# Final-norm sum-of-squares accumulation, float32r decode attention with stacked high/low rows, and a new order for GLA steps, state loads and adaLN weight streaming

A Trainium2 kernel in Tile, reviewed for correctness before it was run.

## The reference

~~~python
import jax, jax.numpy as jnp
from jax import lax
import numpy as np
D_MODEL = 2048
BATCH = 1
SEQ = 256
DEPTH = 1
DEC_BATCH = 8
DEC_SEQ = 8
PAST_LEN = 2048
PAGE_SIZE = 128
N_HEADS = 4
D_QK = D_MODEL // 2
D_V = D_MODEL
DK_HEAD = D_QK // N_HEADS
DV_HEAD = D_V // N_HEADS
GATE_RANK = 16
GATE_NORMALIZER = 16
CHUNK = 16
D_POOL = D_MODEL // 2
POOL_GROUPS = 4
POOL_WINDOWS = (2, 4, 8, 16)
POOL_BUF = 15
POOL_IN_G = D_POOL // POOL_GROUPS
POOL_OUT_G = D_MODEL // POOL_GROUPS
N_IN = 2 * D_QK + 2 * D_V + D_POOL + 2 * D_MODEL + GATE_RANK
D_FF = ((8 * D_MODEL + 3 * 256 - 1) // (3 * 256)) * 256
EPS = 1e-6
kernel_name = "gla_pool_hybrid_adaln_decode_step"
def _rmsnorm(x, g):
    xf = x.astype(jnp.float32)
    y = xf * lax.rsqrt(jnp.mean(xf * xf, axis=-1, keepdims=True) + EPS)
    return (y * g.astype(jnp.float32)).astype(x.dtype)
def _gla(q, k, v, loga, s0):
    B, L, H, _ = q.shape
    n = -(-L // CHUNK)
    pad = n * CHUNK - L
    def prep(a):
        a = jnp.pad(a.astype(jnp.float32), ((0, 0), (0, pad), (0, 0), (0, 0)))
        return a.reshape(B, n, CHUNK, H, a.shape[-1]).transpose(1, 0, 3, 2, 4)
    q, k, v, loga = prep(q), prep(k), prep(v), prep(loga)
    b = jnp.cumsum(loga, axis=3)
    b_last = b[:, :, :, -1:, :]
    qe = q * jnp.exp(b)
    ke = k * jnp.exp(-b)
    kd = k * jnp.exp(b_last - b)
    decay = jnp.exp(b_last[:, :, :, 0, :])
    mask = jnp.tril(jnp.ones((CHUNK, CHUNK), dtype=bool))
    att = jnp.where(mask, jnp.einsum('nbhcd,nbhsd->nbhcs', qe, ke), 0.0)
    o_intra = jnp.einsum('nbhcs,nbhse->nbhce', att, v)
    def step(s, inp):
        qe_n, kd_n, v_n, dec_n = inp
        o = jnp.einsum('bhcd,bhde->bhce', qe_n, s)
        s = dec_n[..., None] * s + jnp.einsum('bhcd,bhce->bhde', kd_n, v_n)
        return s, o
    s_fin, o_inter = lax.scan(step, s0.astype(jnp.float32), (qe, kd, v, decay))
    o = (o_intra + o_inter).transpose(1, 0, 3, 2, 4).reshape(B, n * CHUNK, H, DV_HEAD)[:, :L]
    return o, s_fin
def _pool(u_ext, pos0, w_pool, pool_scale):
    B, T, _ = u_ext.shape
    L = T - POOL_BUF
    uf = u_ext.astype(jnp.float32).reshape(B, T, POOL_GROUPS, POOL_IN_G)
    cs = jnp.concatenate([jnp.zeros((B, 1, POOL_GROUPS, POOL_IN_G), jnp.float32),
                          jnp.cumsum(uf, axis=1)], axis=1)
    end = cs[:, POOL_BUF + 1:]
    u_new = uf[:, POOL_BUF:]
    pos = pos0 + jnp.arange(L)
    outs = []
    for g, w in enumerate(POOL_WINDOWS):
        start = cs[:, POOL_BUF + 1 - w: POOL_BUF + 1 - w + L, g]
        cnt = jnp.minimum(pos + 1, w).astype(jnp.float32)[None, :, None]
        outs.append((end[:, :, g] - start) / cnt - u_new[:, :, g])
    d = jnp.stack(outs, axis=2).astype(u_ext.dtype)
    y = jnp.einsum('blgi,gio->blgo', d, w_pool).reshape(B, L, D_MODEL)
    return y * pool_scale
def _layer(x, c, s0, buf0, pos0, w_ada, b_ada, norm1_g, w_in, w_a2, b_a, gla_norm_g,
           w_pool, pool_scale, w_o, norm2_g, w_gu, w_down):
    B, L, _ = x.shape
    mod = jax.nn.silu(c) @ w_ada + b_ada
    sh1, sc1, g1, sh2, sc2, g2 = [m[:, None, :] for m in jnp.split(mod, 6, axis=-1)]
    h = _rmsnorm(x, norm1_g) * (1 + sc1) + sh1
    p = h @ w_in
    sizes = [D_QK, D_QK, D_V, D_V, D_POOL, D_MODEL, D_MODEL]
    idx = [int(i) for i in np.cumsum(sizes)]
    q, k, v, og, u, ga, gb, alr = jnp.split(p, idx, axis=-1)
    gk = alr @ w_a2 + b_a
    loga = jax.nn.log_sigmoid(gk.astype(jnp.float32)) / GATE_NORMALIZER
    q = q.reshape(B, L, N_HEADS, DK_HEAD) * (DK_HEAD ** -0.5)
    k = k.reshape(B, L, N_HEADS, DK_HEAD)
    v = v.reshape(B, L, N_HEADS, DV_HEAD)
    o, s_new = _gla(q, k, v, loga.reshape(B, L, N_HEADS, DK_HEAD), s0)
    o = _rmsnorm(o, gla_norm_g).reshape(B, L, D_V).astype(x.dtype)
    y_a = o * jax.nn.silu(og)
    u_ext = jnp.concatenate([buf0.astype(u.dtype), u], axis=1)
    y_b = _pool(u_ext, pos0, w_pool, pool_scale)
    buf_new = u_ext[:, -POOL_BUF:]
    merged = jax.nn.sigmoid(ga) * y_a + jax.nn.sigmoid(gb) * y_b
    x = x + g1 * (merged @ w_o)
    h2 = _rmsnorm(x, norm2_g) * (1 + sc2) + sh2
    gate, up = jnp.split(h2 @ w_gu, 2, axis=-1)
    x = x + g2 * ((jax.nn.silu(gate) * up) @ w_down)
    return x, s_new, buf_new
def setup_inputs(seed: int = 0) -> dict:
    key = jax.random.key(seed)
    ks = jax.random.split(key, 24)
    f32 = jnp.float32
    nrm = lambda k, s, sc: jax.random.normal(k, s, f32) * sc
    return {
        "x_prompt": nrm(ks[0], (BATCH, SEQ, D_MODEL), 1.0),
        "x_sample": nrm(ks[1], (DEC_BATCH, DEC_SEQ, D_MODEL), 1.0),
        "state_gla": nrm(ks[2], (DEPTH, DEC_BATCH, N_HEADS, DK_HEAD, DV_HEAD), 1.0),
        "state_pool": nrm(ks[3], (DEPTH, DEC_BATCH, POOL_BUF, D_POOL), 1.0),
        "c_prompt": nrm(ks[4], (BATCH, D_MODEL), 1.0),
        "c_sample": nrm(ks[5], (DEC_BATCH, D_MODEL), 1.0),
        "w_ada": nrm(ks[6], (DEPTH, D_MODEL, 6 * D_MODEL), 0.5 * D_MODEL ** -0.5),
        "b_ada": nrm(ks[7], (DEPTH, 6 * D_MODEL), 0.02),
        "norm1_g": 1.0 + nrm(ks[8], (DEPTH, D_MODEL), 0.1),
        "w_in": nrm(ks[9], (DEPTH, D_MODEL, N_IN), D_MODEL ** -0.5),
        "w_a2": nrm(ks[10], (DEPTH, GATE_RANK, D_QK), GATE_RANK ** -0.5),
        "b_a": nrm(ks[11], (DEPTH, D_QK), 0.1),
        "gla_norm_g": 1.0 + nrm(ks[12], (DEPTH, DV_HEAD), 0.1),
        "w_pool": nrm(ks[13], (DEPTH, POOL_GROUPS, POOL_IN_G, POOL_OUT_G), POOL_IN_G ** -0.5),
        "pool_scale": 1.0 + nrm(ks[14], (DEPTH, D_MODEL), 0.1),
        "w_o": nrm(ks[15], (DEPTH, D_MODEL, D_MODEL), D_MODEL ** -0.5),
        "norm2_g": 1.0 + nrm(ks[16], (DEPTH, D_MODEL), 0.1),
        "w_gu": nrm(ks[17], (DEPTH, D_MODEL, 2 * D_FF), D_MODEL ** -0.5),
        "w_down": nrm(ks[18], (DEPTH, D_FF, D_MODEL), D_FF ** -0.5),
        "final_norm_g": 1.0 + nrm(ks[19], (D_MODEL,), 0.1),
    }
def reference(x_prompt, x_sample, state_gla, state_pool, c_prompt, c_sample,
              w_ada, b_ada, norm1_g, w_in, w_a2, b_a, gla_norm_g, w_pool, pool_scale,
              w_o, norm2_g, w_gu, w_down, final_norm_g):
    xp, xs = x_prompt, x_sample
    gla_p, pool_p, gla_s, pool_s = [], [], [], []
    for l in range(DEPTH):
        lw = (w_ada[l], b_ada[l], norm1_g[l], w_in[l], w_a2[l], b_a[l], gla_norm_g[l],
              w_pool[l], pool_scale[l], w_o[l], norm2_g[l], w_gu[l], w_down[l])
        s0_p = jnp.zeros((BATCH, N_HEADS, DK_HEAD, DV_HEAD), jnp.float32)
        buf0_p = jnp.zeros((BATCH, POOL_BUF, D_POOL), xp.dtype)
        xp, s_p, b_p = _layer(xp, c_prompt, s0_p, buf0_p, 0, *lw)
        xs, s_s, b_s = _layer(xs, c_sample, state_gla[l], state_pool[l], PAST_LEN, *lw)
        gla_p.append(s_p)
        pool_p.append(b_p)
        gla_s.append(s_s)
        pool_s.append(b_s)
    y_prompt = _rmsnorm(xp, final_norm_g)
    y_sample = _rmsnorm(xs, final_norm_g)
    return (y_prompt, y_sample, jnp.stack(gla_p), jnp.stack(pool_p), jnp.stack(gla_s), jnp.stack(pool_s))
_drawn_inputs = setup_inputs
def setup_inputs(seed=0):
    import zlib
    import numpy as np
    out = dict(_drawn_inputs(seed))
    spreads = {}
    factors = {'gla_norm_g': 5.246, 'pool_scale': 3.734}
    for name, (base, spread) in spreads.items():
        noise = np.random.default_rng([zlib.crc32(name.encode()), seed]).standard_normal(out[name].shape)
        drawn = base * np.exp(spread * noise) if base else spread * noise
        out[name] = __import__('jax').numpy.asarray(drawn.astype(out[name].dtype))
    for name, factor in factors.items():
        out[name] = (out[name] * factor).astype(out[name].dtype)
    return out
~~~

## The kernel before

This version gave wrong values:

~~~text
output 0 (1, 256, 2048): relative error 1.816e+00 (under 2e-2 is asked for); farthest at (0, 136, 1208): -30.126937866210938 for -9.984798431396484
output 1 (8, 8, 2048): relative error 3.735e-06 (under 2e-2 is asked for); farthest at (0, 3, 1947): 0.18002833425998688 for 0.1800856590270996
output 2 (1, 1, 4, 256, 512): relative error 5.403e-06 (under 2e-2 is asked for); farthest at (0, 0, 1, 27, 367): 17.01849937438965 for 17.0186824798584
output 3 (1, 1, 15, 1024): relative error 2.817e-06 (under 2e-2 is asked for); farthest at (0, 0, 7, 554): 3.306584596633911 for 3.3066067695617676
output 4 (1, 8, 4, 256, 512): relative error 4.803e-06 (under 2e-2 is asked for); farthest at (0, 0, 1, 50, 380): -15.6437349319458 for -15.643898010253906
output 5 (1, 8, 15, 1024): relative error 1.763e-06 (under 2e-2 is asked for); farthest at (0, 1, 13, 366): -3.202307939529419 for -3.2023329734802246
~~~

Parts that the change does not touch are left out, as marked.

~~~python
from contextlib import ExitStack, nullcontext
import numpy as np
import concourse.bacc as _bacc
import concourse.bass as bass
import concourse.tile as tile
from concourse import mybir
from concourse.masks import make_identity
from concourse.bass_utils import run_bass_kernel_spmd
F32 = mybir.dt.float32
F32R = mybir.dt.float32r
I32 = mybir.dt.int32
AF = mybir.ActivationFunctionType
ALU = mybir.AluOpType
AX = mybir.AxisListType
PSUM = bass.MemoryType.PSUM
DRAM = bass.MemoryType.DRAM
P = 128
TP, NB, LS = 256, 8, 8
TS = NB * LS
T = TP + TS
D = 2048
KT = D // P
FF = 5632
FT = FF // P
H, DK, DV = 4, 256, 512
WINDOWS = (2, 4, 8, 16)
PB = 15
EPS = 1e-6
OQ, OK_, OV, OOG, OU, OGA, OGB, OAL = 0, 1024, 2048, 4096, 6144, 7168, 9216, 11264
UEP = PB + TP
UEW = UEP + NB * (PB + LS)
PSY = 12
WB = 4
AB = 3
SLICES = ((0, 2), (2, 4), (4, 6), (6, 8), (8, 12), (12, 16))
def shape_constants():
# ... lines 37 to 39 left out
    dq = ((s > m) & (s <= c)).astype(np.float32) - ((s > c) & (s <= m)).astype(np.float32)
    e = np.zeros((P, 4, 4), np.float32)
    for j in range(4):
        for i in range(j + 1, 4):
            sv = np.arange(P)
            e[:, j, i] = (sv > 32 * j + 15) & (sv <= 32 * i + 15)
    e = e.reshape(P, 16)
    after = (s > c).astype(np.float32)
    upto = (s <= c).astype(np.float32)
    m0 = np.concatenate([dq, after, e], 1)
    m1 = np.concatenate([dq, after, upto, e], 1)
    ss = np.arange(TS)[:, None]
    cs = np.arange(TS)[None, :]
    same = (ss // LS) == (cs // LS)
    ms = np.zeros((P, 2 * TS), np.float32)
    ms[:TS, :TS] = same & (ss <= cs)
    ms[:TS, TS:] = same & (ss > cs)
    inv = np.zeros((P, 4, 16), np.float32)
    for g, w in enumerate(WINDOWS):
        inv[:, g] = (1.0 / np.minimum(np.arange(16) + 1, w).astype(np.float32))[None]
    cf = np.concatenate([inv.reshape(P, 64), m0, m1, ms], 1).astype(np.float32)
    mask = (s <= c).astype(np.int32)
    r = np.arange(P)[:, None]
    q = np.arange(P)[None, :]
    mp = ((r // 32 == q // 32) & ((r % 32) < 16) & ((q % 32) < 8)
          & ((r % 8) <= (q % 32))).astype(np.int32)
    ci = np.concatenate([mask, mp], 1).astype(np.int32)
    return np.ascontiguousarray(cf), np.ascontiguousarray(ci)
NM0, NM1, NMS = 272, 400, 128
CFW = NM0 + NM1 + NMS + 64
def body(tc, A):
    nc = tc.nc
    ctx = ExitStack()
    cp = ctx.enter_context(tc.tile_pool(name="cp", bufs=1))
    wp = ctx.enter_context(tc.tile_pool(name="wp", bufs=3))
    hcx = ExitStack()
    hp = hcx.enter_context(tc.tile_pool(name="hp", bufs=1, side="right"))
    acx = ExitStack()
    pmain = ctx.enter_context(tc.tile_pool(name="pmain", bufs=2, space=PSUM))
    pmisc = ctx.enter_context(tc.tile_pool(name="pmisc", bufs=4, space=PSUM))
    dp = ctx.enter_context(tc.tile_pool(name="dp", bufs=1, space=DRAM))
# ... lines 81 to 84 left out
    def misc():
        return pmisc.tile([P, 512], F32, tag="m", name=nm("pm"))
    V, S, G, PE = nc.vector, nc.scalar, nc.gpsimd, nc.tensor
    def exp_ln_set(after):
        with tc.issue_after(after):
            return S.preload_act_table_set("natural_log_exp_and_others")
    def rsqrt(out, in_, scale):
        S.activation(out, in_, AF.Ln, scale=scale, bias=epst)
        S.activation(out, out, AF.Exp, scale=-0.5)
    cst = cp.tile([P, 2 * P + 64], F32, name="cst")
    msk = cp.tile([P, 2 * P], I32, name="msk")
    ident = cst[:, 0:P]
    ones = cst[:, P:2 * P]
    V.memset(ones, 1.0)
    invc = cst[:, 2 * P:2 * P + 64]
    cumr = cp.tile([P, NM0 + NM1 + NMS], F32R, name="cumr")
    M0, M1, MS = cumr[:, 0:NM0], cumr[:, NM0:NM0 + NM1], cumr[:, NM0 + NM1:NM0 + NM1 + NMS]
    epst = cp.tile([P, 1], F32, name="epst")
    V.memset(epst, EPS)
    onet = cp.tile([P, 1], F32, name="onet")
    V.memset(onet, 1.0)
    mod = cp.tile([P, 6 * KT, 9], F32, name="mod")
    scT = cp.tile([P, KT, 32], F32, name="scT")
    bada = cp.tile([P, 6 * KT], F32, name="bada")
    vec = cp.tile([P, 4 * KT + 4], F32, name="vec")
    N1G, N2G, FG, PSC, GNG = vec[:, 0:16], vec[:, 16:32], vec[:, 32:48], vec[:, 48:64], vec[:, 64:68]
    alr = cp.tile([P, 3 * P], F32, name="alr")
    def tr(out, in_):
        k = in_.shape[0]
        PE.transpose(out, in_, ident[:k, :k])
    identr = cp.tile([P, P], F32R, name="identr")
    def trr(out, in_):
        PE.transpose(out.bitcast(F32R), in_, identr)
    more = []
    last_raw = []
    last_mm = []
    def raw_chunk(src, nk, nn, pool=None, tag="raw", bufs=3):
        if pool is None and more:
            more.reverse()
            if more[0] is not None:
                pool, bufs = more[0], 2
        t = (pool or wp).tile([P, nk, nn], F32, tag=tag, bufs=bufs, name=nm("raw"))
        last_raw[:] = [nc.sync.dma_start(t, src).ins]
        return t
    def split(raw):
        n = raw.shape[2]
        hi = wp.tile([P, 512 // n, n], F32R, tag="whi", bufs=WB, name=nm("whi"))
        lo = wp.tile([P, 512 // n, n], F32R, tag="wlo", bufs=WB, name=nm("wlo"))
        hi, lo = hi[:, 0:raw.shape[1]], lo[:, 0:raw.shape[1]]
        S.copy(hi, raw)
        V.tensor_sub(lo, raw, hi.bitcast(F32))
        return hi, lo
    def split_chunk(src, nk, nn):
        raw = raw_chunk(src, nk, nn)
        step = 512 // nn
        for k in range(0, nk, step):
            hi, lo = split(raw[:, k:min(k + step, nk)])
            for j in range(hi.shape[1]):
                yield k + j, hi[:, j], lo[:, j]
    def mm3(ps, whi, wlo, xhi, xlo, start, stop):
        PE.matmul(ps, lhsT=whi, rhs=xhi, start=start, stop=False)
        PE.matmul(ps, lhsT=whi, rhs=xlo, start=False, stop=False)
        last_mm[:] = [PE.matmul(ps, lhsT=wlo, rhs=xhi, start=False, stop=stop).ins]
    def proj(w, col, k0, k1, xh, xl, between=None, halves=False):
        ps = pmain.tile([P, 2, 512], F32, tag="pm", name=nm("ps"))
        for c0 in range(k0, k1, 4):
            nk = min(4, k1 - c0)
            parts = [(i, c0 + j, whi, wlo) for j, whi, wlo in split_chunk(w[:, c0:c0 + nk, col:col + 256], nk, 256)
                     for i in range(2)]
            if halves and c0 + nk == k1:
                parts.sort(key=lambda p: p[0])
            for i, kt, whi, wlo in parts:
                mm3(ps[:, i, :T], whi[:, i * P:(i + 1) * P], wlo[:, i * P:(i + 1) * P],
                    xh[kt], xl[kt], kt == k0, kt == k1 - 1)
            if between:
                between(c0 - k0)
        return ps
    def projs(wcols, k0, k1, xh, xl):
        pp = [pmain.tile([P, 2, 512], F32, tag="pm", name=nm("ps")) for _ in wcols]
# ... lines 164 to 172 left out
    def proj2(w, col, k0, k1, xh, xl):
        pp = [pmain.tile([P, 2, 512], F32, tag="pm", name=nm("ps")) for _ in range(2)]
# ... lines 175 to 187 left out
    def hada_load(sec, b0, pool, eng):
        blk = sec * KT + b0
        t = pool.tile([P, KT, 2 * P], F32, tag="araw", bufs=2, name=nm("hraw"))
# ... lines 191 to 193 left out
    def hada(sec, b0, t, pool):
# ... lines 195 to 202 left out
        sb = pool.tile([P, w], F32, tag="adasb", name=nm("adasb"))
# ... lines 204 to 215 left out
    PLAN = [(sec, b, 2, 16) for sec in (4, 2, 3) for b in range(0, KT, 2)] + [(5, 0, 4, 16), (5, 4, 4, 16), (5, 8, 4, 8), (5, 12, 4, 8)]
    BURSTS = [(sec, b, nb, k0, nk) for sec, b, nb, nk in PLAN for k0 in range(0, KT, nk)]
    AMIX, AEND = 24, 26
# ... lines 219 to 221 left out
    ada_ps = []
    def ada_piece(after=None):
        n, t, r = ada_want.pop(0)
        sec, b, nb, k0, nk = BURSTS[n]
# ... lines 226 to 229 left out
    tick = cp.tile([P, 1], F32, name="tick")
    def anchor(src):
        return G.tensor_copy(tick, src).ins
    def ada_load(n, bufs, tag="big"):
        if n < len(BURSTS) and n not in ada_raw:
            sec, b, nb, k0, nk = BURSTS[n]
            t = ada_raw[n] = apool[0].tile([P, nk, nb * P], F32, tag=tag, bufs=bufs, name=nm("araw"))
            ada_want.extend((n, t, r) for r in range(0, nk, min(nk, 16 // nb)))
    def ada_all(after=None):
        while ada_want:
            ada_piece(after)
    def ada_burst():
# ... lines 242 to 258 left out
        for q in range(0, nb, 2):
            wq = min(2, nb) * P
            sb = apool[0].tile([P, wq], F32, tag="adasb", name=nm("adasb"))
# ... lines 262 to 280 left out
    hh = [hp.tile([P, T], F32R, tag="hh%d" % k, name="hh%d" % k) for k in range(KT)]
    hl = [hp.tile([P, T], F32R, tag="hl%d" % k, name="hl%d" % k) for k in range(KT)]
    def hilo(hi, lo, x):
        S.copy(hi, x)
        V.tensor_sub(lo, x, hi.bitcast(F32))
# ... lines 286 to 289 left out
    xspill = dp.tile([KT, P, T], F32, name="xspill")
    mix = ExitStack()
    gp = mix.enter_context(tc.tile_pool(name="gp", bufs=1))
    merged = [gp.tile([P, 4, T], F32, name="mg%d" % k) for k in range(H)]
    class G0:
        pass
    def new_group(h):
        g = G0()
        g.h = h
        g.q = gp.tile([P, 2, T], F32, tag="q", name=nm("q"))
        g.k = gp.tile([P, 2, T], F32, tag="k", name=nm("k"))
        g.v = gp.tile([P, 4, T], F32, tag="v", name=nm("v"))
        g.u = gp.tile([P, 2, UEW], F32, tag="u", name=nm("u"))
        g.gb = merged[h]
        return g
    def new_gates(g):
        g.og = gp.tile([P, 4, T], F32, tag="og", name=nm("og"))
        g.ga = merged[2] if g.h == 0 else None
    def u_parts(g):
        return g.u[:, :, PB:UEP], g.u[:, :, UEP:UEW].rearrange("p f (b t) -> p f b t", t=PB + LS)
    def evac(ps, g, kind, i, acc):
        with tc.high_priority():
            evac_now(ps, g, kind, i, acc)
    def evac_now(ps, g, kind, i, acc):
        src = ps[:, :, 0:T]
        if kind == "u":
# ... lines 316 to 338 left out
    def gates(g, kind, i, src):
# ... lines 340 to 343 left out
        sg = gp.tile([P, 2, T], F32, tag="sg", name=nm("sg"))
# ... lines 345 to 356 left out
    def w4(shape, dt=F32):
        return lps[0].tile(shape, dt, tag="w4", bufs=4, name=nm("w4"))
    def pool_steps(g):
        h = g.h
        E = {}
        st = []
        u = g.u
        def s_sp():
            E["sp"] = gp.tile([NB * PB, 256], F32, tag="sp", name=nm("sp"))
# ... lines 366 to 376 left out
        def s_buf():
# ... lines 378 to 386 left out
            t = lps[0].tile([P, DV], F32, tag="sf", name=nm("nb"))[:, 0:256]
# ... lines 388 to 392 left out
        def s_win():
# ... lines 394 to 396 left out
            while ws < WINDOWS[h]:
                t = w4([P, 2, UEW])
                V.tensor_tensor(t[:, :, ws:], cur[:, :, ws:], cur[:, :, 0:UEW - ws], op=ALU.add)
                if 2 * ws < WINDOWS[h]:
                    V.tensor_copy(t[:, :, 0:ws], cur[:, :, 0:ws])
# ... lines 402 to 405 left out
            up, us = u_parts(g)
            cp_, cs = cur[:, :, PB:UEP], cur[:, :, UEP:UEW].rearrange("p f (b t) -> p f b t", t=PB + LS)
            V.scalar_tensor_tensor(d[:, :, 0:TP], cp_, 1.0 / w, up, op0=ALU.mult, op1=ALU.subtract)
            for f in range(2):
# ... lines 410 to 413 left out
            dh = lps[0].tile([P, 2, T], F32R, tag="dh", name=nm("dh"))
            dl = lps[0].tile([P, 2, T], F32R, tag="dl", name=nm("dl"))
            hilo(dh, dl, d)
            E["dh"], E["dl"] = dh, dl
        st.append(s_win)
        def s_y():
            pp = [pmain.tile([P, 2, 512], F32, tag="pm", name=nm("psy")) for _ in range(2)]
            for k, whi, wlo in split_chunk(A["w_pool"][0, h].rearrange("(k p) n -> p k n", p=P), 2, 512):
                for e in range(4):
                    mm3(pp[e // 2][:, e % 2, :T], whi[:, e * P:(e + 1) * P], wlo[:, e * P:(e + 1) * P],
                        E["dh"][:, k], E["dl"][:, k], k == 0, k == 1)
            for i, ps in enumerate(pp):
                for e in range(2):
                    ee = 2 * i + e
                    V.scalar_tensor_tensor(g.gb[:, ee], ps[:, e, 0:T], PSC[:, 4 * h + ee:4 * h + ee + 1], g.gb[:, ee],
                                           op0=ALU.mult, op1=ALU.mult)
        return st, [s_y]
    with tc.tile_pool(name="head", bufs=1) as xp:
        junk = xp.tile([P, D], F32, name="junk")
# ... lines 433 to 435 left out
        xn = [xp.tile([P, D], F32, name="xn%d" % i) for i in range(3)]
        G.memset(xn[2][TS:P], 0.0)
        x2d = A["x_prompt"][0]
        V.memset(scT, 0.0)
        make_identity(nc, ident)
        S.copy(identr, ident)
        pt = misc()
        for k in range(KT):
            tr(pt[:, 16 * k:16 * k + 9], crow[:, k * P:(k + 1) * P])
        csig = xp.tile([P, KT, 9], F32, name="csig")
# ... lines 446 to 448 left out
        vr0 = xp.tile([6 * KT, P], F32, name="vr0")
        nc.sync.dma_start(vr0, A["b_ada"].rearrange("o (r p) -> (o r) p", p=P))
        vr1 = xp.tile([4 * KT + 4, P], F32, name="vr1")
        for j, n in enumerate(("norm1_g", "norm2_g", "final_norm_g", "pool_scale")):
            a = A[n] if n == "final_norm_g" else A[n][0]
            nc.sync.dma_start(vr1[16 * j:16 * j + 16, :], a.rearrange("(r p) -> r p", p=P))
# ... lines 455 to 460 left out
        tr(pt[:, 0:96], vr0)
        tr(pt[:, 96:164], vr1)
        V.tensor_copy(bada, pt[:, 0:96])
        V.tensor_copy(vec, pt[:, 96:164])
        ssq = xp.tile([P, 3], F32, name="ssq")
        V.memset(ssq, 1.0)
        for i in range(3):
# ... lines 468 to 472 left out
        dg = xp.tile([P, 3, P], F32, name="dg")
        for i in range(3):
            V.tensor_scalar(dg[:, i], ident, ssq[:, i:i + 1], None, op0=ALU.mult)
            PE.matmul(prs[:, i * P:(i + 1) * P], lhsT=ones, rhs=dg[:, i], start=True, stop=True)
        rx = xp.tile([P, T], F32, name="rx")
        V.tensor_copy(rx, prs[:, 0:T])
        xhs = {}
        spilt = []
        def h_pre(k):
# ... lines 482 to 484 left out
            xT = xp.tile([P, T], F32, tag="xT", bufs=2, name=nm("xT"))
            xh = xhs[k] = xp.tile([P, T], F32, tag="xh", bufs=4, name=nm("xh"))
            S.copy(xT, pt[:, 0:T])
            V.tensor_tensor(xh, pt[:, 0:T], rx, op=ALU.mult)
            spilt.append(nc.gpsimd.dma_start(xspill[k], xT).ins)
# ... lines 490 to 520 left out
        for si, (k0, k1) in enumerate(SLICES):
            last = k1 == KT
            bg = [] if last else [f for b in range(*SLICES[si + 1], 2) for f in h_rows(b)]
            if last:
                with tc.issue_after(spilt[-1]):
                    walr = xp.tile([P, KT, 32], F32, name="walr")
# ... lines 527 to 529 left out
                    cum = xp.tile([P, NM0 + NM1 + NMS], F32, name="cum")
# ... lines 531 to 533 left out
            for ui, (kind, i, col) in enumerate(us):
# ... lines 535 to 543 left out
                if last and ui == 0:
                    alr_proj(walr, cum)
                if last and ui == 0:
                    pst, psy = pool_steps(g0)
                    pst.pop(0)()
                    pst.pop(0)()
                if last and ui in (0, 1):
                    ada_load(ui, 2, "araw")
                    ada_all()
                if last and ui in (2, 3, 5, 6):
                    ada_burst()
                    if ui < 5:
                        ada_load(len(ada_done) + 1, 2, "araw")
                        ada_all()
    apool[0] = acx.enter_context(tc.tile_pool(name="ap", bufs=1, side="right"))
    lp = mix.enter_context(tc.tile_pool(name="lp", bufs=1))
    lps.append(lp)
    qeP = lp.tile([P, 2, NB, 32], F32, name="qeP")
    keP = lp.tile([P, 2, NB, 32], F32, name="keP")
    kdP = lp.tile([P, 2, NB, 32], F32R, name="kdP")
    vTP = lp.tile([P, 4, NB, 32], F32R, name="vTP")
    attT = lp.tile([P, 3, P], F32, name="attT")
    attP = lp.tile([P, 2, P], F32, name="attP")
    G.memset(qeP, 0.0)
    G.memset(keP, 0.0)
    G.memset(attT, 0.0)
    G.memset(attP, 0.0)
    def gla_steps(g):
        h = g.h
        st = []
        E = {}
        def s_wa2():
            wa2 = E["wa2"] = w4([P, DK])
            G.memset(wa2, 0.0)
# ... lines 578 to 580 left out
        def s_gk():
            pa, pb = misc(), misc()
            for s in range(3):
                PE.matmul((pa, pa, pb)[s][:, DK * (s % 2):DK * (s % 2) + DK], lhsT=alr[:, s * P:(s + 1) * P], rhs=E["wa2"],
                          start=True, stop=True)
            t1 = w4([P, 3, DK])
            lg = w4([P, 3, DK])
# ... lines 588 to 599 left out
            E["o"] = lp.tile([P, 4, T], F32, tag="EQK", name=nm("EQK"))
            E["EQ"], E["EK"] = E["o"][:, 0:2], E["o"][:, 2:4]
            E["dec"] = lp.tile([P, 2, NB], F32, tag="dec", name=nm("dec"))
            E["EX"] = lp.tile([P, 2, 480], F32, tag="EX", name=nm("EX"))
        def s_exp(d):
            def f():
                pa, pb = misc(), misc()
                ds = slice(d * P, (d + 1) * P)
                for ps, s, rhs, a, b in ((pa, 0, M0, 0, NM0), (pa, 2, MS, NM0, NM0 + NMS), (pb, 1, M1, 0, NM1)):
                    PE.matmul(ps[:, a:b], lhsT=E["lgh"][:, s, ds], rhs=rhs, start=True, stop=False)
                    PE.matmul(ps[:, a:b], lhsT=E["lgl"][:, s, ds], rhs=rhs, start=False, stop=True)
                EQ, EK, EX = E["EQ"][:, d], E["EK"][:, d], E["EX"][:, d]
                i16 = 1.0 / 16.0
# ... lines 613 to 620 left out
        def s_prod():
            EQ, EK, EX, q, k = E["EQ"], E["EK"], E["EX"], g.q, g.k
            for d in range(2):
                V.tensor_tensor(qeP[:, d, :, 0:LS], s3(EQ[:, d, TP:T]), s3(q[:, d, TP:T]), op=ALU.mult)
                kk = s3(k[:, d, TP:T])
                V.tensor_tensor(keP[:, d, :, 0:LS], s3(EK[:, d, TP:T]), kk, op=ALU.mult)
                V.tensor_copy(E["dec"][:, d], s3(EQ[:, d, TP:T])[:, :, LS - 1])
            for d in range(2):
                G.tensor_copy(keP[:, d, :, LS:2 * LS], keP[:, d, :, 0:LS])
            V.tensor_tensor(EX[:, :, 416:480], EX[:, :, 416:480], k[:, :, TP:T], op=ALU.mult)
            for d in range(2):
                kd4 = kdP[:, d].rearrange("p b (c t) -> p b c t", t=LS)
                kd = s3(EX[:, d, 416:480]).unsqueeze(2).broadcast_to([P, NB, 2, LS])
                V.tensor_copy(kd4[:, :, 0:2, :], kd)
                V.tensor_tensor(kd4[:, :, 2:4, :], kd, kd4[:, :, 0:2, :].bitcast(F32), op=ALU.subtract)
# ... lines 636 to 642 left out
            for d in range(2):
                V.tensor_scalar(E["kdA"][:, d], EX[:, d, 0:P], EX[:, d, 399:400], None, op0=ALU.mult)
        def s_vstack():
            for e in range(4):
                v4 = vTP[:, e].rearrange("p b (c t) -> p b c t", t=LS)
                v = s3(g.v[:, e, TP:T])
                for c in (0, 2):
                    S.copy(v4[:, :, c, :], v)
                for c in (1, 3):
                    V.tensor_tensor(v4[:, :, c, :], v, v4[:, :, 0, :].bitcast(F32), op=ALU.subtract)
# ... lines 653 to 690 left out
        def s_nat2():
            vp = lp.tile([P, 2, DV], F32R, tag="vp", name=nm("vp"))
# ... lines 693 to 697 left out
            E["vp"] = vp
        def s_nat3():
            pt = misc()
            for d in range(2):
# ... lines 702 to 705 left out
            E["kdn"] = kdn
        def s_kpn(gg):
            def f():
                kpn = E["kpn"] = w4([P, DK], F32R)
# ... lines 710 to 714 left out
        def s_o(e2):
            def f():
                pt = misc()
                for e in (2 * e2, 2 * e2 + 1):
                    po = pt[:, (e % 2) * TP:(e % 2) * TP + TP]
                    PE.matmul(po, lhsT=E["vn"][:, 0, e * P:(e + 1) * P],
                              rhs=attT[:, 0:2].rearrange("p a t -> p (a t)"), start=True, stop=False)
                    PE.matmul(po[:, P:TP], lhsT=E["vn"][:, 1, e * P:(e + 1) * P], rhs=attT[:, 2],
                              start=False, stop=True)
                S.copy(E["o"][:, 2 * e2:2 * e2 + 2, 0:TP], pt.rearrange("p (e t) -> p e t", e=2))
            return f
        def s_sfin(d):
            def f():
                pt = misc()
                for s in range(2):
                    PE.matmul(pt, lhsT=E["kdn"][:, s, d * P:(d + 1) * P], rhs=E["vn"][:, s],
                              start=s == 0, stop=s == 1)
                t = lp.tile([P, DV], F32, tag="sf", name=nm("sf"))
                S.copy(t, pt)
                nc.gpsimd.dma_start(A["o_gp"][0, 0, h, d * P:(d + 1) * P, :], t)
            return f
        def s_attP():
            for gg in range(2):
                pt = misc()
                for d in range(2):
                    PE.matmul(pt[:, 0:P], lhsT=keP[:, d, 4 * gg:4 * gg + 4, :].rearrange("p b r -> p (b r)"),
                              rhs=qeP[:, d, 4 * gg:4 * gg + 4, :].rearrange("p b r -> p (b r)"),
                              start=d == 0, stop=d == 1)
                V.copy_predicated(attP[:, gg], msk[:, P:2 * P], pt[:, 0:P])
        def s_load(gg):
            def f():
                for d in range(2):
                    if gg == 0 and d == 0:
                        after = anchor(g.v[:, 2, 0:1] if h > 0 else E["EX"][:, 1, 0:1])
                    t = E["S0", gg, d] = lp.tile([P, 4, DV], F32, tag="S0", bufs=2, name=nm("S0"))
                    with tc.issue_after(after) if gg == 0 else nullcontext():
                        nc.gpsimd.dma_start(t, A["state_gla"][0, 4 * gg:4 * gg + 4, h, d * P:(d + 1) * P, :]
                                            .rearrange("b p e -> p b e"))
            return f
        def s_inter(gg):
            def f():
                pt = E["oi"] = misc()
                PE.matmul(pt, lhsT=attP[:, gg], rhs=E["vp"][:, gg].bitcast(F32), start=True, stop=False,
                          skip_group_check=True)
                for d in (1, 0):
                    for j in range(4):
                        PE.matmul(pt[32 * j:32 * j + 32, :], lhsT=qeP[:, d, 4 * gg + j, :], rhs=E["S0", gg, d][:, j],
                                  start=False, stop=d == 0, tile_position=(0, 32 * j), skip_group_check=True)
            return f
        def s_oback(gg):
            def f():
                t = lp.tile([P, DV], F32, tag="sf", name=nm("osn"))
                S.copy(t, E["oi"])
                p2 = misc()
                for e in range(4):
                    tr(p2[:, e * P:(e + 1) * P], t[:, e * P:(e + 1) * P])
                src = p2.rearrange("p (e j t) -> p e j t", e=4, t=32)
                for e in range(4):
                    V.tensor_copy(s3(E["o"][:, e, TP + 32 * gg:TP + 32 * gg + 32]), src[:, e, :, 0:LS])
            return f
        def s_state(gg, d):
            def f():
                t = E["S0", gg, d]
                pts = [misc() for j in range(4)]
                for j in range(4):
# ... lines 780 to 787 left out
                for j in range(4):
                    c = 4 * gg + j
                    V.scalar_tensor_tensor(t[:, j], t[:, j], E["dec"][:, d, c:c + 1], pts[j], op0=ALU.mult, op1=ALU.add)
                nc.gpsimd.dma_start(A["o_gs"][0, 4 * gg:4 * gg + 4, h, d * P:(d + 1) * P, :]
                                    .rearrange("b p e -> p b e"), t)
            return f
        def s_norm():
            o = E["o"]
            acc = lp.tile([P, T], F32, tag="acc", name=nm("acc"))
# ... lines 797 to 799 left out
            for e in range(3):
                V.tensor_tensor(acc, acc, sq[:, e], op=ALU.add)
            pt = misc()
            PE.matmul(pt[:, 0:T], lhsT=ones, rhs=acc, start=True, stop=True)
            rs = acc
            with tc.high_priority():
                exp_ln_set(S.copy(lp.tile([P, 1], F32, tag="one", name=nm("one")), pt[:, 0:1]).ins)
                rsqrt(rs, pt[:, 0:T], 1.0 / DV)
            for e in range(4):
                V.scalar_tensor_tensor(o[:, e], o[:, e], GNG[:, e:e + 1], rs, op0=ALU.mult, op1=ALU.mult)
        if h > 0:
            st += [s_load(0), s_load(1)]
        st += [s_wa2, s_gk, s_exp(0), s_exp(1)]
        if h == 0:
            st += [s_load(0), s_load(1)]
        st += [s_prod, s_vstack, s_nat2, s_nat3, s_attP,
               s_kpn(0), s_inter(0), s_oback(0)]
        for d in range(2):
            st += [s_state(0, d)]
        st += [s_att, s_nat, s_o(0), s_o(1), s_sfin(0), s_sfin(1), s_kpn(1), s_inter(1), s_oback(1)]
        for d in range(2):
            st += [s_state(1, d)]
        st += [s_norm]
        return st, E
    def merge_step(g, E):
        def f():
            for e in range(4):
                o = E["o"][:, e]
                V.tensor_tensor(o, o, g.og[:, e], op=ALU.mult)
                V.tensor_tensor(g.gb[:, e], o, g.gb[:, e], op=ALU.add)
        return f
    queue = []
    def pump(n):
        for _ in range(min(n, len(queue))):
            queue.pop(0)()
    with tc.issue_after(spilt[-1]):
        nc.gpsimd.dma_start(A["o_ps"][0, :, 0:PB - LS, :], A["state_pool"][0, :, LS:PB, :])
    st, E = gla_steps(g0)
    def sig0():
        for kind in ("og", "ga", "gb"):
            for i in range(2):
                gates(g0, kind, i, getattr(g0, kind)[:, 2 * i:2 * i + 2, :])
    queue += pst + st[:PSY] + [sig0] + st[PSY:] + psy + [merge_step(g0, E)]
    RATE = 10
    BURST_UNITS = (None, (1, 3, 9, 10)) + ((0, 1, 2, 3, 6, 8, 9, 10),) * 2
    LOAD_UNITS = (None, (0, 1, 7, 9, 10)) + ((0, 1, 2, 5, 6, 8, 9, 10),) * 2
    for h in range(1, H):
        pump(RATE)
        g = new_group(h)
        order = units(h) if h == 3 else units(h)[9:] + units(h)[:9]
        for ui, (kind, i, col) in enumerate(order):
            if kind == "og" and i == 0:
                pump(len(queue))
                new_gates(g)
            ps = proj(win, col, 0, KT, hh, hl)
            evac(ps, g, kind, i, None)
            if kind == "u":
                pump(len(queue))
                st, E = gla_steps(g)
                pst, psy = pool_steps(g)
                queue += pst + st
            if ui in BURST_UNITS[h]:
                ada_burst()
            if ui in LOAD_UNITS[h] and len(ada_done) < AMIX:
                ada_load(len(ada_done), 1)
                done = g.og if kind == "ga" else getattr(g, kind)
                ada_all(None if ui in BURST_UNITS[h] else anchor(done[:, 2 * i, PB:PB + 1]))
            pump(RATE)
        queue += psy + [merge_step(g, E)]
    pump(len(queue))
    mh = [hp.tile([P, T], F32R, tag="hh%d" % k, name="mh%d" % k) for k in range(KT)]
    ml = [hp.tile([P, T], F32R, tag="hl%d" % k, name="ml%d" % k) for k in range(KT)]
# ... lines 872 to 875 left out
    fp = ctx.enter_context(tc.tile_pool(name="fp", bufs=1))
    fa = ctx.enter_context(tc.tile_pool(name="fa", bufs=1))
    wcx = ExitStack()
    apool[0] = wcx.enter_context(tc.tile_pool(name="aw", bufs=1))
    x1 = [fp.tile([P, T], F32, name="x1_%d" % k) for k in range(KT)]
    acc = fp.tile([P, 3 * P], F32, tag="acc", name="acc1")[:, 0:T]
    def sq_acc(acc, k, first):
        if first:
            return S.activation(acc, x1[k], AF.Square).ins
        sq = fp.tile([P, T], F32, tag="sq", bufs=2, name=nm("sq"))
        ins = S.activation(sq, x1[k], AF.Square).ins
        V.tensor_tensor(acc, acc, sq, op=ALU.add)
        return ins
    def residual(ps, i, k, sec):
        V.scalar_tensor_tensor(x1[k][:, 0:TP], ps[:, i, 0:TP], modp(sec, k), x1[k][:, 0:TP],
                               op0=ALU.mult, op1=ALU.add)
        t = fp.tile([P, TS], F32, tag="rt", bufs=2, name=nm("rt"))
        V.tensor_tensor(s3(t), s3(ps[:, i, TP:T]), mods(sec, k), op=ALU.mult)
        V.tensor_tensor(x1[k][:, TP:T], x1[k][:, TP:T], t, op=ALU.add)
    xs = fp.tile([P, KT, TS], F32, name="xs")
    tiny = fp.tile([P, 1], F32, name="tiny")
    def x1_rows(c):
        if c == 0:
            with tc.issue_after(last_raw[0]):
                for k in (2 * ui, 2 * ui + 1):
                    nc.sync.dma_start(x1[k], xspill[k])
    ada_load(AMIX, 2)
    ada_load(AMIX + 1, 2)
    for ui in range(8):
        ps = proj(wo, 256 * ui, 0, KT, mh, ml, between=x1_rows)
        for i in range(2):
            residual(ps, i, 2 * ui + i, 2)
            k = 2 * ui + i
            sq = sq_acc(acc, k, k == 0)
            if k == 12:
                exp_ln_set(sq)
            gi = G.tensor_tensor(s3(xs[:, k]), s3(x1[k][:, TP:T]), mods(4, k), op=ALU.mult).ins
            if ada_want and k >= 4:
                ada_piece(gi)
    def rstd_bcast(acc):
        pt = misc()
        last_mm[:] = [PE.matmul(pt[:, 0:T], lhsT=ones, rhs=acc, start=True, stop=True).ins]
        rs = fp.tile([P, T], F32, tag="rs", name=nm("rs"))
        rsqrt(rs, pt[:, 0:T], 1.0 / D)
        return rs
    more[:] = [fa, None]
    ada_burst()
    rs = rstd_bcast(acc)
    ada_burst()
    h2h = [hp.tile([P, T], F32R, tag="hh%d" % k, name="h2h%d" % k) for k in range(KT)]
    h2l = [hp.tile([P, T], F32R, tag="hl%d" % k, name="h2l%d" % k) for k in range(KT)]
    for k in range(KT):
        t = fa.tile([P, T], F32, tag="h2", bufs=3, name=nm("h2"))
        V.scalar_tensor_tensor(t[:, 0:TP], x1[k][:, 0:TP], modp(4, k), rs[:, 0:TP], op0=ALU.mult, op1=ALU.mult)
        eng = V if k < 2 else G
        eng.tensor_tensor(t[:, TP:T], xs[:, k], rs[:, TP:T], op=ALU.mult)
        eng.tensor_tensor(s3(t[:, TP:T]), s3(t[:, TP:T]), mods(3, k), op=ALU.add)
        S.activation(h2h[k][:, 0:TP], t[:, 0:TP], AF.Identity, bias=modp(3, k))
        S.copy(h2h[k][:, TP:T], t[:, TP:T])
        V.scalar_tensor_tensor(h2l[k][:, 0:TP], t[:, 0:TP], modp(3, k), h2h[k][:, 0:TP].bitcast(F32),
                               op0=ALU.add, op1=ALU.subtract)
        V.tensor_sub(h2l[k][:, TP:T], t[:, TP:T], h2h[k][:, TP:T].bitcast(F32))
    wcx.close()
    f2 = ctx.enter_context(tc.tile_pool(name="f2", bufs=1))
    bcx = ExitStack()
    apool[0] = bcx.enter_context(tc.tile_pool(name="ax", bufs=1))
    acc2 = fp.tile([P, 3 * P], F32, tag="acc", name="acc2")
    G.memset(acc2[:, T:], 0.0)
    parts = ((0, 22), (22, 44))
    def squares(ps, t, start, stop):
        with tc.high_priority():
            for a in range(3):
                PE.matmul(ps[:, 2 * a:2 * a + 2], lhsT=t[:, a * P:(a + 1) * P], rhs=ones[:, 0:2], start=start,
                          stop=stop, skip_group_check=True)
    for pi, (f0, f1) in enumerate(parts):
        ah, al = {}, {}
        for f in range(f0, f1, 2):
            sg = fa.tile([P, 2, T], F32, tag="sg", name=nm("sg"))
# ... lines 954 to 961 left out
            th = f2.tile([P, 2, T], F32R, tag="ah%d" % ((f - f0) // 2), name=nm("ah"))
            tl = f2.tile([P, 2, T], F32R, tag="al%d" % ((f - f0) // 2), name=nm("al"))
            hilo(th, tl, sg)
            for j in range(2):
                ah[f + j], al[f + j] = th[:, j], tl[:, j]
            if pi == 0 and f >= 2:
                if f in (4, 8, 12, 16):
                    ada_burst()
# ... lines 970 to 974 left out
        else:
            hcx.close()
            yp = ctx.enter_context(tc.tile_pool(name="yp", bufs=1, side="right"))
            yn = [yp.tile([P, D], F32, name="yn%d" % i) for i in range(3)]
            xgs = [yp.tile([P, 3 * P], F32, name="xg%d" % i) for i in range(2)]
            sqs = [yp.tile([P, 3 * P], F32, name="sql%d" % i) for i in range(2)]
            for t in xgs + sqs:
                G.memset(t[:, T:3 * P], 0.0)
        for ui in range(8):
            ps = proj(wdn, 256 * ui, f0, f1, ah, al, halves=pi == 1 and ui == 7)
            for i in range(2):
                k = 2 * ui + i
                residual(ps, i, k, 5)
                if pi == 1:
                    if ui < 7:
                        sq_acc(acc2[:, 0:T], k, k == 0)
                    else:
                        S.activation(sqs[i][:, 0:T], x1[k], AF.Square)
                        if i == 0:
                            pss = misc()
                            squares(pss, acc2, True, False)
                        squares(pss, sqs[i], False, i == 1)
                    xg = xgs[k % 2]
                    S.activation(xg[:, 0:T], x1[k], AF.Copy, scale=FG[:, k:k + 1])
                    pt = misc()
                    for a in range(3):
                        tr(pt[:, a * P:(a + 1) * P], xg[:, a * P:(a + 1) * P])
                    for a in range(3):
                        n = P if a < 2 else TS
                        (S.copy if a == 0 else V.tensor_copy)(yn[a][:n, k * P:(k + 1) * P], pt[:n, a * P:(a + 1) * P])
            if pi == 1 and ui == 5:
                S.activation(tiny, acc2[:, 0:1], AF.Sqrt)
    rr = fp.tile([P, 6], F32, name="rr")
    with tc.high_priority():
        S.activation(rr, pss[:, 0:6], AF.Sqrt, scale=1.0 / D, bias=epst)
        V.reciprocal(rr, rr)
    ys = A["y_s"].rearrange("b t d -> (b t) d")
    for a in range(3):
        n = P if a < 2 else TS
        for c in range(2):
            sl = yn[a][:n, c * 1024:(c + 1) * 1024]
            if c == 0:
                V.tensor_scalar(sl, sl, rr[:n, 2 * a:2 * a + 1], None, op0=ALU.mult)
            else:
                S.activation(sl, sl, AF.Copy, scale=rr[:n, 2 * a:2 * a + 1])
# ... lines 1020 to 1022 left out
INS = ("x_prompt", "x_sample", "state_gla", "state_pool", "c_prompt", "c_sample", "w_ada", "b_ada", "norm1_g",
       "w_in", "w_a2", "b_a", "gla_norm_g", "w_pool", "pool_scale", "w_o", "norm2_g", "w_gu", "w_down",
       "final_norm_g")
OUTS = (("y_p", (1, TP, D)), ("y_s", (NB, LS, D)), ("o_gp", (1, 1, H, DK, DV)), ("o_pp", (1, 1, PB, 1024)),
        ("o_gs", (1, NB, H, DK, DV)), ("o_ps", (1, NB, PB, 1024)))
def kernel(**inputs):
# ... lines 1029 to 1031 left out
    A = {n: nc.dram_tensor(n, a.shape, mybir.dt.from_np(a.dtype), kind="ExternalInput").ap()
         for n, a in arrays.items()}
    for n, s in OUTS:
        A[n] = nc.dram_tensor(n, s, F32, kind="ExternalOutput").ap()
# ... lines 1036 to 1040 left out
~~~

## The change

The change opens the final sum-of-squares PSUM region with one zero matmul, so that the six columns of the three row blocks accumulate together. The masked decode attention becomes a float32r matmul: its four row copies per batch hold high, high, low and low parts against values stacked as high, low, high, low. GLA gate work for heads 1 to 3 now starts after the first value unit and the rest after the second. The pool projection evacuates each bank as it finishes, and adaLN pieces and raw weight buffers are spread earlier through the output projection.

~~~diff
--- before.py
+++ after.py
@@ -60,10 +60,9 @@
     cf = np.concatenate([inv.reshape(P, 64), m0, m1, ms], 1).astype(np.float32)
     mask = (s <= c).astype(np.int32)
     r = np.arange(P)[:, None]
     q = np.arange(P)[None, :]
-    mp = ((r // 32 == q // 32) & ((r % 32) < 16) & ((q % 32) < 8)
-          & ((r % 8) <= (q % 32))).astype(np.int32)
+    mp = ((r // 32 == q // 32) & ((q % 32) < 8) & ((r % 8) <= (q % 32))).astype(np.int32)
     ci = np.concatenate([mask, mp], 1).astype(np.int32)
     return np.ascontiguousarray(cf), np.ascontiguousarray(ci)
 NM0, NM1, NMS = 272, 400, 128
 CFW = NM0 + NM1 + NMS + 64
@@ -105,10 +104,11 @@
     V.memset(onet, 1.0)
     mod = cp.tile([P, 6 * KT, 9], F32, name="mod")
     scT = cp.tile([P, KT, 32], F32, name="scT")
     bada = cp.tile([P, 6 * KT], F32, name="bada")
-    vec = cp.tile([P, 4 * KT + 4], F32, name="vec")
+    vec = cp.tile([P, 4 * KT + 6], F32, name="vec")
     N1G, N2G, FG, PSC, GNG = vec[:, 0:16], vec[:, 16:32], vec[:, 32:48], vec[:, 48:64], vec[:, 64:68]
+    LOW, SIGN = vec[:, 68:69], vec[:, 69:70]
     alr = cp.tile([P, 3 * P], F32, name="alr")
     def tr(out, in_):
         k = in_.shape[0]
         PE.transpose(out, in_, ident[:k, :k])
@@ -116,8 +116,9 @@
     def trr(out, in_):
         PE.transpose(out.bitcast(F32R), in_, identr)
     more = []
     last_raw = []
+    last_hi = []
     last_mm = []
     def raw_chunk(src, nk, nn, pool=None, tag="raw", bufs=3):
         if pool is None and more:
             more.reverse()
@@ -132,8 +133,9 @@
         lo = wp.tile([P, 512 // n, n], F32R, tag="wlo", bufs=WB, name=nm("wlo"))
         hi, lo = hi[:, 0:raw.shape[1]], lo[:, 0:raw.shape[1]]
         S.copy(hi, raw)
         V.tensor_sub(lo, raw, hi.bitcast(F32))
+        last_hi[:] = [hi]
         return hi, lo
     def split_chunk(src, nk, nn):
         raw = raw_chunk(src, nk, nn)
         step = 512 // nn
@@ -417,16 +419,16 @@
             E["dh"], E["dl"] = dh, dl
         st.append(s_win)
         def s_y():
             pp = [pmain.tile([P, 2, 512], F32, tag="pm", name=nm("psy")) for _ in range(2)]
-            for k, whi, wlo in split_chunk(A["w_pool"][0, h].rearrange("(k p) n -> p k n", p=P), 2, 512):
-                for e in range(4):
-                    mm3(pp[e // 2][:, e % 2, :T], whi[:, e * P:(e + 1) * P], wlo[:, e * P:(e + 1) * P],
+            w = list(split_chunk(A["w_pool"][0, h].rearrange("(k p) n -> p k n", p=P), 2, 512))
+            for ee in range(4):
+                ps = pp[ee // 2][:, ee % 2, 0:T]
+                for k, whi, wlo in w:
+                    mm3(ps, whi[:, ee * P:(ee + 1) * P], wlo[:, ee * P:(ee + 1) * P],
                         E["dh"][:, k], E["dl"][:, k], k == 0, k == 1)
-            for i, ps in enumerate(pp):
-                for e in range(2):
-                    ee = 2 * i + e
-                    V.scalar_tensor_tensor(g.gb[:, ee], ps[:, e, 0:T], PSC[:, 4 * h + ee:4 * h + ee + 1], g.gb[:, ee],
+                with tc.high_priority():
+                    V.scalar_tensor_tensor(g.gb[:, ee], ps, PSC[:, 4 * h + ee:4 * h + ee + 1], g.gb[:, ee],
                                            op0=ALU.mult, op1=ALU.mult)
         return st, [s_y]
     with tc.tile_pool(name="head", bufs=1) as xp:
         junk = xp.tile([P, D], F32, name="junk")
@@ -460,9 +462,9 @@
         pt = misc()
         tr(pt[:, 0:96], vr0)
         tr(pt[:, 96:164], vr1)
         V.tensor_copy(bada, pt[:, 0:96])
-        V.tensor_copy(vec, pt[:, 96:164])
+        V.tensor_copy(vec[:, 0:68], pt[:, 96:164])
         ssq = xp.tile([P, 3], F32, name="ssq")
         V.memset(ssq, 1.0)
         for i in range(3):
             n = P if i < 2 else TS
@@ -563,12 +565,15 @@
     kdP = lp.tile([P, 2, NB, 32], F32R, name="kdP")
     vTP = lp.tile([P, 4, NB, 32], F32R, name="vTP")
     attT = lp.tile([P, 3, P], F32, name="attT")
     attP = lp.tile([P, 2, P], F32, name="attP")
+    attR = lp.tile([P, 2, P], F32R, name="attR")
     G.memset(qeP, 0.0)
     G.memset(keP, 0.0)
     G.memset(attT, 0.0)
     G.memset(attP, 0.0)
+    V.tensor_reduce(LOW, ident.rearrange("p (a c) -> p a c", c=32)[:, :, 16:32], axis=AX.XY, op=ALU.add)
+    V.tensor_scalar(SIGN, LOW, -2.0, 1.0, op0=ALU.mult, op1=ALU.add)
     def gla_steps(g):
         h = g.h
         st = []
         E = {}
@@ -625,9 +630,10 @@
                 kk = s3(k[:, d, TP:T])
                 V.tensor_tensor(keP[:, d, :, 0:LS], s3(EK[:, d, TP:T]), kk, op=ALU.mult)
                 V.tensor_copy(E["dec"][:, d], s3(EQ[:, d, TP:T])[:, :, LS - 1])
             for d in range(2):
-                G.tensor_copy(keP[:, d, :, LS:2 * LS], keP[:, d, :, 0:LS])
+                kc = keP[:, d].rearrange("p b (c t) -> p b c t", t=LS)
+                G.tensor_copy(kc[:, :, 1:4, :], kc[:, :, 0:1, :].broadcast_to([P, NB, 3, LS]))
             V.tensor_tensor(EX[:, :, 416:480], EX[:, :, 416:480], k[:, :, TP:T], op=ALU.mult)
             for d in range(2):
                 kd4 = kdP[:, d].rearrange("p b (c t) -> p b c t", t=LS)
                 kd = s3(EX[:, d, 416:480]).unsqueeze(2).broadcast_to([P, NB, 2, LS])
@@ -739,9 +745,13 @@
                 for d in range(2):
                     PE.matmul(pt[:, 0:P], lhsT=keP[:, d, 4 * gg:4 * gg + 4, :].rearrange("p b r -> p (b r)"),
                               rhs=qeP[:, d, 4 * gg:4 * gg + 4, :].rearrange("p b r -> p (b r)"),
                               start=d == 0, stop=d == 1)
-                V.copy_predicated(attP[:, gg], msk[:, P:2 * P], pt[:, 0:P])
+                a, ar = attP[:, gg], attR[:, gg]
+                V.copy_predicated(a, msk[:, P:2 * P], pt[:, 0:P])
+                S.copy(ar, a)
+                V.tensor_scalar(a, a, LOW, None, op0=ALU.mult)
+                V.scalar_tensor_tensor(ar, ar.bitcast(F32), SIGN, a, op0=ALU.mult, op1=ALU.add)
         def s_load(gg):
             def f():
                 for d in range(2):
                     if gg == 0 and d == 0:
@@ -753,10 +763,9 @@
             return f
         def s_inter(gg):
             def f():
                 pt = E["oi"] = misc()
-                PE.matmul(pt, lhsT=attP[:, gg], rhs=E["vp"][:, gg].bitcast(F32), start=True, stop=False,
-                          skip_group_check=True)
+                PE.matmul(pt, lhsT=attR[:, gg], rhs=E["vp"][:, gg], start=True, stop=False, skip_group_check=True)
                 for d in (1, 0):
                     for j in range(4):
                         PE.matmul(pt[32 * j:32 * j + 32, :], lhsT=qeP[:, d, 4 * gg + j, :], rhs=E["S0", gg, d][:, j],
                                   start=False, stop=d == 0, tile_position=(0, 32 * j), skip_group_check=True)
@@ -806,14 +815,9 @@
                 exp_ln_set(S.copy(lp.tile([P, 1], F32, tag="one", name=nm("one")), pt[:, 0:1]).ins)
                 rsqrt(rs, pt[:, 0:T], 1.0 / DV)
             for e in range(4):
                 V.scalar_tensor_tensor(o[:, e], o[:, e], GNG[:, e:e + 1], rs, op0=ALU.mult, op1=ALU.mult)
-        if h > 0:
-            st += [s_load(0), s_load(1)]
-        st += [s_wa2, s_gk, s_exp(0), s_exp(1)]
-        if h == 0:
-            st += [s_load(0), s_load(1)]
-        st += [s_prod, s_vstack, s_nat2, s_nat3, s_attP,
+        st += [s_wa2, s_gk, s_exp(0), s_exp(1), s_load(0), s_load(1), s_prod, s_vstack, s_nat2, s_nat3, s_attP,
                s_kpn(0), s_inter(0), s_oback(0)]
         for d in range(2):
             st += [s_state(0, d)]
         st += [s_att, s_nat, s_o(0), s_o(1), s_sfin(0), s_sfin(1), s_kpn(1), s_inter(1), s_oback(1)]
@@ -840,32 +844,38 @@
             for i in range(2):
                 gates(g0, kind, i, getattr(g0, kind)[:, 2 * i:2 * i + 2, :])
     queue += pst + st[:PSY] + [sig0] + st[PSY:] + psy + [merge_step(g0, E)]
     RATE = 10
-    BURST_UNITS = (None, (1, 3, 9, 10)) + ((0, 1, 2, 3, 6, 8, 9, 10),) * 2
-    LOAD_UNITS = (None, (0, 1, 7, 9, 10)) + ((0, 1, 2, 5, 6, 8, 9, 10),) * 2
+    BURST_UNITS = (None, (1, 3, 9, 10), (0, 2, 3, 4, 5, 7, 9, 10), (1, 2, 3, 4, 6, 7, 9, 10))
+    LOAD_UNITS = (None, (0, 1, 7, 9, 10)) + BURST_UNITS[2:]
     for h in range(1, H):
         pump(RATE)
         g = new_group(h)
+        st, E = gla_steps(g)
         order = units(h) if h == 3 else units(h)[9:] + units(h)[:9]
         for ui, (kind, i, col) in enumerate(order):
             if kind == "og" and i == 0:
                 pump(len(queue))
                 new_gates(g)
             ps = proj(win, col, 0, KT, hh, hl)
             evac(ps, g, kind, i, None)
+            if kind == "v" and i == 1:
+                pump(len(queue))
+                queue += st
             if kind == "u":
-                pump(len(queue))
-                st, E = gla_steps(g)
                 pst, psy = pool_steps(g)
-                queue += pst + st
+                queue[:0] = pst
             if ui in BURST_UNITS[h]:
                 ada_burst()
             if ui in LOAD_UNITS[h] and len(ada_done) < AMIX:
                 ada_load(len(ada_done), 1)
                 done = g.og if kind == "ga" else getattr(g, kind)
                 ada_all(None if ui in BURST_UNITS[h] else anchor(done[:, 2 * i, PB:PB + 1]))
             pump(RATE)
+            if kind == "v" and i == 0:
+                pump(len(queue))
+                queue += [st.pop(0) for _ in range(4)]
+                pump(len(queue))
         queue += psy + [merge_step(g, E)]
     pump(len(queue))
     mh = [hp.tile([P, T], F32R, tag="hh%d" % k, name="mh%d" % k) for k in range(KT)]
     ml = [hp.tile([P, T], F32R, tag="hl%d" % k, name="ml%d" % k) for k in range(KT)]
@@ -894,32 +904,37 @@
         V.tensor_tensor(x1[k][:, TP:T], x1[k][:, TP:T], t, op=ALU.add)
     xs = fp.tile([P, KT, TS], F32, name="xs")
     tiny = fp.tile([P, 1], F32, name="tiny")
     def x1_rows(c):
+        if c == 8 and ui > 0 and ada_want:
+            go = fp.tile([P, 1], F32, tag="go", bufs=2, name=nm("go"))
+            V.tensor_copy(go, last_hi[0][:, 0, 0:1].bitcast(F32))
+            ada_piece(anchor(go))
         if c == 0:
             with tc.issue_after(last_raw[0]):
                 for k in (2 * ui, 2 * ui + 1):
                     nc.sync.dma_start(x1[k], xspill[k])
     ada_load(AMIX, 2)
     ada_load(AMIX + 1, 2)
     for ui in range(8):
+        if ui == 1:
+            more[:] = [fa, None]
         ps = proj(wo, 256 * ui, 0, KT, mh, ml, between=x1_rows)
         for i in range(2):
             residual(ps, i, 2 * ui + i, 2)
             k = 2 * ui + i
             sq = sq_acc(acc, k, k == 0)
             if k == 12:
                 exp_ln_set(sq)
             gi = G.tensor_tensor(s3(xs[:, k]), s3(x1[k][:, TP:T]), mods(4, k), op=ALU.mult).ins
-            if ada_want and k >= 4:
+            if ada_want and i == 1:
                 ada_piece(gi)
     def rstd_bcast(acc):
         pt = misc()
         last_mm[:] = [PE.matmul(pt[:, 0:T], lhsT=ones, rhs=acc, start=True, stop=True).ins]
         rs = fp.tile([P, T], F32, tag="rs", name=nm("rs"))
         rsqrt(rs, pt[:, 0:T], 1.0 / D)
         return rs
-    more[:] = [fa, None]
     ada_burst()
     rs = rstd_bcast(acc)
     ada_burst()
     h2h = [hp.tile([P, T], F32R, tag="hh%d" % k, name="h2h%d" % k) for k in range(KT)]
@@ -941,12 +956,12 @@
     apool[0] = bcx.enter_context(tc.tile_pool(name="ax", bufs=1))
     acc2 = fp.tile([P, 3 * P], F32, tag="acc", name="acc2")
     G.memset(acc2[:, T:], 0.0)
     parts = ((0, 22), (22, 44))
-    def squares(ps, t, start, stop):
+    def squares(ps, t, stop):
         with tc.high_priority():
             for a in range(3):
-                PE.matmul(ps[:, 2 * a:2 * a + 2], lhsT=t[:, a * P:(a + 1) * P], rhs=ones[:, 0:2], start=start,
+                PE.matmul(ps[:, 2 * a:2 * a + 2], lhsT=t[:, a * P:(a + 1) * P], rhs=ones[:, 0:2], start=False,
                           stop=stop, skip_group_check=True)
     for pi, (f0, f1) in enumerate(parts):
         ah, al = {}, {}
         for f in range(f0, f1, 2):
@@ -991,10 +1006,12 @@
                     else:
                         S.activation(sqs[i][:, 0:T], x1[k], AF.Square)
                         if i == 0:
                             pss = misc()
-                            squares(pss, acc2, True, False)
-                        squares(pss, sqs[i], False, i == 1)
+                            PE.matmul(pss[:, 0:6], lhsT=ones, rhs=acc2[:, T:T + 6], start=True, stop=False,
+                                      skip_group_check=True)
+                            squares(pss, acc2, False)
+                        squares(pss, sqs[i], i == 1)
                     xg = xgs[k % 2]
                     S.activation(xg[:, 0:T], x1[k], AF.Copy, scale=FG[:, k:k + 1])
                     pt = misc()
                     for a in range(3):
~~~

## The check

The check is the build for the chip, then a run in the instruction-level simulator with its race detector on. The run must end, and the outputs must be finite and agree with the reference within bounds. The ways it can end:

A. it passes
B. a data race: two accesses to the same memory (SBUF, PSUM or DRAM) that nothing orders, a PSUM bank conflict among them
C. a semaphore race: a wait that different increments can meet, or an increment or clear that is not ordered with a wait and can change what the wait sees
D. deadlock or hang: instructions wait on each other for ever, whether the build finds the cycle, the simulator stops, or the run times out
E. NaN or inf turns up in an output or on the way
F. wrong values: finite, but they differ from the reference by more than the check allows
G. a read of memory that was never written or still holds another tile's data, or an access out of bounds
H. the build refuses the kernel: no space, an operand or instruction that the hardware rules do not allow, or a check of the builder such as low-precision accumulation
I. the chip stops the program with an error

## The review, before the run

**Final norm.** The old code issued three `start=True` matmuls into columns 0:2, 2:4 and 4:6 of one bank.
- By the Trainium skill's PSUM page, each start clears the written bits of the whole bank in the quadrants it writes. Blocks 0 and 1 therefore lost the `acc2` sum and kept only k = 14 and 15, while block 2 survived.
- Two sixteenths of the energy scales y_p by about sqrt(8) = 2.83, a relative error near 1.83. The reported 1.816 with a correct y_s fits, so no second prompt fault needs to be assumed.
- The new opener writes `pss[:, 0:6]` from `acc2[:, T:T + 6]`, columns 320 to 325, zeroed by `G.memset(acc2[:, T:], 0.0)`. It sets all six columns' bits on 128 partitions.
- Every later matmul has `start=False` and overlaps the opener's columns, so Tile keeps the order even though `squares` has high priority.

**Decode attention.**
- `LOW` sums identity columns 16 to 31 of each 32, so it is 1 where p % 32 >= 16. `SIGN` is 1 − 2·LOW.
- Upper rows: hi·1 + 0. Lower rows: −hi + att. `vTP` copies are hi, lo, hi, lo, so all four products appear exactly once.
- `keP` now fills copies 1:4, and the wider `mp` admits them.
- `attP` entries outside the mask stay zero through the multiply. Masked entries are rewritten for each head.
- `attR` is fully written by `S.copy` before its in-place read. Both of its writers output F32R.
- The start matmul covers the full bank and all quadrants before the F32 tile-position matmuls.
- `vec` grew to 70 columns and its copy is limited to 0:68, so shapes agree.

**Step order.**
- `st` has 28 steps. The first four run after v0 and 24 are queued at v1, after `pump(len(queue))`.
- `s_load(0)` anchors on `g.v[:, 2, 0:1]`, which v1 has just written.
- The old code queued all GLA steps at `u`, which implies q, k and v precede `u`.
- Earlier-head users of `EQK`, `EX` and `v` are traced before the new first writes. Head 0 keeps its old step list.
- `merge_step(g, E)` receives the right `E`.

**adaLN counts.**
- Bursts are 4 + 4 + 8 + 8 = 24 = `AMIX`. In heads 2 and 3 each burst frees the single `big` slot before the next load.
- Two loads give eight pieces in the `w_o` phase. One goes at ui 0, two each at ui 1 to 3, and the last at ui 4, so none is left for the later `ada_burst()`.
- `last_hi[0]` is read before any further split, and the tile keeps its slot until its last reader. The anchor and the piece both use Pool.

**Pool projection.** `list(split_chunk(...))` holds two of four `whi` and `wlo` slots. Each `ee` has its own bank, so evacuating one while PE writes the next does not collide.

**Raw buffers.** `more` is set earlier, but `fa` is opened before `aw` and `fa` already grew while `aw` was open (tag `h2`). Its raw tag is the same size as before.

**Doubtful places.**
1. Space: `attR` adds 1 KiB per partition in `lp`, while `hp`, `gp`, `wp`, `ap` and two 8 KiB `S0` slots are live. A sum over visible tiles comes close to the usable 208 KiB. Hidden tag sharing (`w4`) decides it.
2. Slots: `s_win` now runs while `kpn` is live in `w4` (four slots). The window chain needs two at once. Even with one more long-lived tile there it fits, and `s_state`, which frees `kpn`, does not depend on `s_win`. `s_load(1)` now precedes `s_sp` in code, but the `sp` DMA does not wait for an `S0` slot.

The least trusted place is the SBUF room for `attR`, then the `w4` order. Tile generates all semaphores, and no new access escapes its tracking.

A 74%, B 2%, C 1%, D 6%, E 1%, F 5%, G 2%, H 8%, I 1%

Forecast: A

## The result

The version passed the check. It also gave the right result on a Trainium2 chip.

## Why

**Final sum of squares.** The earlier run decides this part. Its y_p had relative error 1.816 while y_s agreed to 3.7e-6. The old `squares(pss, acc2, True, False)` issued three `start=True` matmuls into columns 0:2, 2:4 and 4:6 of one bank.

The Trainium skill's PSUM page says such a start clears the written bits of the whole bank in the quadrants it writes. After the third start only columns 4:6 were still marked, so k = 14 overwrote the sums of the two prompt blocks and k = 15 was added. Two sixteenths of the energy gives a factor of about sqrt(8) = 2.83, an error near 1.83. The third block, which holds the 64 sample rows, was untouched.

Now one matmul carries `start=True`: `PE.matmul(pss[:, 0:6], lhsT=ones, rhs=acc2[:, T:T + 6], start=True, stop=False,`. Its operand is columns 320 to 325, which `G.memset(acc2[:, T:], 0.0)` zeroes and `sq_acc(acc2[:, 0:T], ...)` never writes. It therefore adds nothing and marks all six columns on 128 partitions.

Each later `start=False` matmul writes two of those six columns. The overlap is a dependency, so high priority cannot lift it over the opener. An opener reading `acc2[:, 0:6]` would have added real sums to every row (not run).

**Decode attention.** `S.copy(ar, a)` takes the rounded part before `V.tensor_scalar(a, a, LOW, None, op0=ALU.mult)` overwrites `a`. Both touch `attP`, so the write waits for the read. Upper rows become hi + 0 and lower rows −hi + att.

`s_vstack` puts hi in copies 0 and 2 and the remainder in copies 1 and 3, so the four row copies give each of the four products once. Filling copies 1:4 of `keP` and dropping `(r % 32) < 16` from the mask belong together. With either left out, the lower rows are zero and the low part of the attention is lost. How large that error would be is not known (not run). Without `SIGN`, lower rows would hold about twice att and the intra-chunk term would come out near three times too large (not run).

Entries outside the mask keep the zero of `G.memset(attP, 0.0)`, because a multiply by 0 or 1 leaves zero. Entries inside it are rewritten by `copy_predicated` for every head.

**Step order.** After v0 the code drains the queue, then runs exactly four steps: `s_wa2`, `s_gk` and the two `s_exp`. `pump` takes steps from the front and `queue +=` adds them at the back, so the previous head's `merge_step`, which reads the old one-slot `EQK` tile, stands ahead of the new head's first write to that tag.

Had the four steps been put at the front of a queue that still held `merge_step`, the new write would stand earlier in code than the old tile's last reader. The writer would then wait for a slot that the later reader still needs (not run). A fifth step popped at v0 would be `s_load(0)`, whose anchor reads `g.v[:, 2, 0:1]` before v1 writes it (not run).

**adaLN counts.** Bursts are 4 + 4 + 8 + 8 = 24 = `AMIX`. Bursts 24 and 25 give four pieces each. The output projection takes one at ui 0, two at each of ui 1 to 3, and one at ui 4.

**Vector tile.** `vec` grew to 70 columns, and `V.tensor_copy(vec[:, 0:68], pt[:, 96:164])` keeps both sides at 68.

**Not settled.** No run isolates one part of the change. The new errors are not printed. That `attR` fits in SBUF and that the four `w4` slots suffice is shown by the pass, not by a full count of the visible lines. The same holds for q and k coming before v1, because `units` is not visible.

## On a chip

A simulator pass by itself leaves open what a real core's PSUM holds at the start, since by the Trainium skill's PSUM page written bits and data persist from whatever ran before. The code answers that for `pss` with a single start matmul over all six columns, and the reported chip run gave the right result.

## The review in hindsight

The deciding step was the final norm. The review worked the old starts through the zero-region rule, got an error near 1.83 against the reported 1.816, and concluded from that fit and the correct y_s that no second prompt fault needed to be assumed. It then showed that the opener marks all six columns and overlaps every later matmul.

One step was weaker than it reads: "The old code queued all GLA steps at `u`, which implies q, k and v precede `u`." The new code queues `s_prod`, which reads `g.q` and `g.k`, at v1. The needed fact is that q and k precede v1, and the quoted sentence does not give it. `units` is not visible, so only the run settles it.

The doubt over SBUF room was fairly marked as resting on hidden lines; neither it nor the doubt over the `w4` slots came true.

## What to carry to other kernels

When several accumulations share a PSUM bank and quadrant, count the matmuls that carry a start flag: a second one clears the bits of sums still open beside it. One zero matmul over the union of their columns and partitions opens them together and, by overlapping every later write, gives Tile the dependency that keeps it first. A wrong run can often be matched to a mechanism by working out the size of the error and which outputs escape it.
